# A change to a kernel

A Trainium2 kernel in Tile. Each change is traced through the code before it is run; then its result is given, and at the end why.

## The inputs

From the reference program:

~~~python
D_MODEL = 2048
BATCH = 1
SEQ = 512
DEPTH = 1
HEAD_DIM = 128
D_ATTN = D_MODEL // 2
N_ATTN_HEADS = D_ATTN // HEAD_DIM
D_GMLP = D_MODEL - D_ATTN
N_GMLP_HEADS = D_GMLP // HEAD_DIM
D_MIX = D_ATTN + D_GMLP
CHUNK = 128
Q_BLOCK = 128
D_FF = 4 * D_MODEL
D_IN_PROJ = 3 * D_ATTN + N_ATTN_HEADS + 2 * D_GMLP
EPS = 1e-6
kernel_name = "hymba_fox_gmlp_hybrid_block"
_first_inputs = setup_inputs
_narrow_inputs = setup_inputs
~~~

The reference program's inputs, by name, type and shape:

~~~text
x: float32 [1, 512, 2048]
norm_mix_g: float32 [1, 2048]
w_in: float32 [1, 2048, 5128]
b_f: float32 [1, 8]
gmlp_ln_g: float32 [1, 1024]
gmlp_ln_b: float32 [1, 1024]
w_s: float32 [1, 8, 128, 128]
b_s: float32 [1, 8, 128]
attn_out_g: float32 [1, 1024]
gmlp_out_g: float32 [1, 1024]
w_out: float32 [1, 2048, 2048]
norm_ffn_g: float32 [1, 2048]
w_ff1: float32 [1, 2048, 8192]
w_ff2: float32 [1, 8192, 2048]
norm_final_g: float32 [2048]
~~~

## The kernel

This version passes the check below. Parts that the changes do not touch are left out, as marked.

~~~python
# ... lines 1 to 4 stand in the diff
from concourse._compat import with_exitstack
F32 = mybir.dt.float32
F32R = mybir.dt.float32r
BF16 = mybir.dt.bfloat16
AF = mybir.ActivationFunctionType
ALU = mybir.AluOpType
AX = mybir.AxisListType
PE = mybir.EngineType.PE
P = 128
D = 2048
S = 512
NT = S // P
KT = D // P
DA = 1024
H = 8
DFF = 8192
NU = DFF // 512
EPS = 1e-6
GELU_C = math.sqrt(2.0 / math.pi)
GELU_B = 0.044715
MASKED = -1.0e30
G_MIX, G_OUT, G_FFN, B_S, B_F, G_LAST = 0, 16, 32, 48, 56, 57
AHEAD = 3
@with_exitstack
# ... lines 29 to 40 stand in the diff
    def s8(name, dtype=F32):
        return s8_pool.tile([P, 4, 512], dtype, tag="s8", name=name)
    def t2(name, dtype=F32):
        return t2_pool.tile([P, 512], dtype, tag="t2", name=name)
    def mm(name):
        return ps_mm.tile([P, 512], F32, tag="mm", name=name)
    def ax(name, which=0):
        return ps_ax.tile([P, 512], F32, tag=f"ax{which}", name=name)
    def f(ap):
        return ap.bitcast(F32)
    warm = t2("warm").bitcast(BF16)[:, 0:512]
    nc.vector.memset(warm, 0.0)
    nc.scalar.copy(sm.tile([P, 1], F32, tag="r", name="act_warm"), warm[:, 0:1])
    ident = const.tile([P, P], F32, name="ident")
    make_identity(nc, ident)
    ones_r = const.tile([P, P], F32R, name="ones_r")
    nc.gpsimd.memset(f(ones_r), 1.0)
    neg_half = const.tile([P, 1], F32, name="neg_half")
    nc.gpsimd.memset(neg_half, -0.5)
    one_col = const.tile([P, 1], F32, name="one_col")
    nc.gpsimd.memset(one_col, 1.0)
    mask = const.tile([P, P], F32, name="mask")
    nc.gpsimd.memset(mask, 0.0)
    nc.gpsimd.affine_select(out=mask, in_=mask, pattern=[[-1, P]], compare_op=ALU.is_ge,
                            fill=MASKED, base=0, channel_multiplier=1)
    cols = const.tile([P, 73], F32, name="cols")
    pwarm = ax("pwarm")
    for _ in range(12):
        nc.tensor.matmul(pwarm, lhsT=warm[:, 0:P], rhs=warm, start=True, stop=True)
    xh = [xs_pool.tile([P, 512], F32R, tag="xs", name=f"xh{k}") for k in range(KT)]
    xl = [xs_pool.tile([P, 512], F32R, tag="xs", name=f"xl{k}") for k in range(KT)]
    ss1 = const.tile([P, 512], F32, tag="ssum", name="ss1")
    xr = [s8(f"xr{c}") for c in range(4)]
    nc.scalar.dma_start(out=cols, in_=cols_in)
    def load_x(k, n, eng=None):
        (eng or nc.sync).dma_start(out=xr[k // 4][:, k % 4:k % 4 + n, :], in_=xT[k:k + n].rearrange("k p c -> p k c"))
    def split_x(k):
        t = xr[k // 4][:, k % 4, :]
        nc.scalar.copy(xh[k], t)
        nc.vector.tensor_tensor(xl[k], t, f(xh[k]), ALU.subtract)
    def square_x(k):
        t = xr[k // 4][:, k % 4, :]
        if k == 0:
            nc.scalar.activation(ss1, t, AF.Square)
        else:
            nc.scalar.activation(t, t, AF.Square)
            nc.gpsimd.tensor_tensor(ss1, ss1, t, ALU.add)
    def inv_root(dst, src, n, m, eps=EPS):
        nc.vector.tensor_scalar(dst, src, 1.0 / n, eps, ALU.mult, ALU.add)
        nc.gpsimd.tensor_tensor(dst, dst, neg_half[:, 0:1].broadcast_to([P, m]), ALU.pow)
    def sum_inv_root(r, ss, n, name):
        pr = ax(f"pr_{name}", 1)
        for tb in range(NT):
            nc.tensor.matmul(pr[:, tb:tb + 1], lhsT=ss[:, tb * P:(tb + 1) * P], rhs=one_col,
                             start=True, stop=True)
        inv_root(r, pr[:, 0:NT], n, NT)
    def spread_parts(r, name):
        dg, dh, dl = t2(f"dg_{name}"), t2(f"dh_{name}", F32R), t2(f"dl_{name}", F32R)
        for tb in range(NT):
            nc.vector.tensor_scalar(dg[:, tb * P:(tb + 1) * P], ident, r[:, tb:tb + 1], None, ALU.mult)
        nc.scalar.copy(dh, dg)
        nc.vector.tensor_tensor(dl, dg, f(dh), ALU.subtract)
        return dh, dl
    def spread(dst, dh, dl, name):
        pb = ax(f"pb_{name}", 1)
        nc.tensor.matmul(pb, lhsT=ones_r, rhs=dh, start=True, stop=False)
        nc.tensor.matmul(pb, lhsT=ones_r, rhs=dl, start=False, stop=True)
        nc.vector.tensor_copy(dst, pb)
    def mm3(ps, ah, al, bh, bl, start, stop):
        nc.tensor.matmul(ps, lhsT=ah, rhs=bh, start=start, stop=False)
        nc.tensor.matmul(ps, lhsT=ah, rhs=bl, start=False, stop=False)
        nc.tensor.matmul(ps, lhsT=al, rhs=bh, start=False, stop=stop)
    def split_w(raw, gcol, name, pool, tags):
        wh = pool.tile([P, 512], F32R, tag=tags[0], name=f"wh_{name}")
        wl = pool.tile([P, 512], F32R, tag=tags[1], name=f"wl_{name}")
        if gcol is None:
            nc.scalar.copy(wh, raw)
            nc.vector.tensor_tensor(wl, raw, f(wh), ALU.subtract)
        else:
            g = cols[:, gcol:gcol + 1]
            nc.scalar.activation(wh, raw, AF.Copy, scale=g)
            nc.vector.scalar_tensor_tensor(wl, raw, g, f(wh), ALU.mult, ALU.subtract)
        return wh, wl
    def load_pair(src, name, parts=1):
        raw = raw_pool.tile([P, 2, 512], F32, tag="raw", name=f"raw_{name}")
        flat = raw.rearrange("p a b -> p (a b)")
        for i in range(parts):
            c = slice(i * 1024 // parts, (i + 1) * 1024 // parts)
            nc.sync.dma_start(out=flat[:, c], in_=src[:, c])
        return raw
    units = []
    def unit(name, src, piece, nk, gcol, act, feature_major, done, pre=None, split=None, post=None):
        units.append(dict(name=name, src=src, piece=piece, nk=nk, gcol=gcol, act=act,
                          feature_major=feature_major, done=done, pre=pre, split=split,
                          post=post))
    tasks = []
    def start_task(gen, wait=1):
        tasks.append([wait, gen])
    def tick():
        for t in list(tasks):
            t[0] -= 1
            if t[0] <= 0:
                try:
                    t[0] = next(t[1])
                except StopIteration:
                    tasks.remove(t)
    def run_units():
        steps = [(u, k) for u in units for k in range(u["nk"])]
        ready, raws = {}, {}
        def prepare(i):
            u, k = steps[i]
            if u["pre"]:
                u["pre"](k)
            if k % 2 == 0:
                raws[0] = load_pair(u["src"][u["piece"] + k // 2], f"{u['name']}_{k}", 2 if u["pre"] and i == 0 else 1)
            if u["split"]:
                u["split"](k)
            ready[i] = split_w(raws[0][:, k % 2, :], None if u["gcol"] is None else u["gcol"] + k,
                               f"{u['name']}_{k}", w_pool, ("wh", "wl"))
            if u["post"]:
                u["post"](k)
        n = 0
        for i, (u, k) in enumerate(steps):
            while n < len(steps) and n <= i + AHEAD:
                prepare(n)
                n += 1
            if k == 0:
                u["ps"] = [mm(f"ps_{u['name']}_{m}") for m in range(4)]
            wh, wl = ready.pop(i)
            ah, al = u["act"](k)
            for m in range(4):
                c = slice(m * P, (m + 1) * P)
                first, last = k == 0, k == u["nk"] - 1
                if u["feature_major"]:
                    mm3(u["ps"][m], wh[:, c], wl[:, c], ah, al, first, last)
                else:
                    mm3(u["ps"][m], ah[:, c], al[:, c], wh, wl, first, last)
            if k == u["nk"] - 1:
                u["done"](u["ps"])
            tick()
        units.clear()
    def xact(k):
        return xh[k], xl[k]
    r1 = const.tile([P, NT], F32, name="r1")
    rB = const.tile([P, 512], F32, tag="rB", name="rB")
    def norm1_task():
        sum_inv_root(r1, ss1, D, "mix")
        parts = spread_parts(r1, "mix")
        yield 2
        spread(rB, *parts, "mix")
    v_half = {}
    def v_done(half):
        def done(ps):
            vh, vl = s8(f"vh{half}", F32R), s8(f"vl{half}", F32R)
            for tb in range(NT):
                r = r1[:, tb:tb + 1]
                nc.scalar.activation(vh[:, tb, :], ps[tb], AF.Copy, scale=r)
                nc.vector.scalar_tensor_tensor(vl[:, tb, :], ps[tb], r, f(vh[:, tb, :]), ALU.mult, ALU.subtract)
            v_half[half] = (vh, vl)
            if half == 0:
                gates()
        return done
    nFr = const.tile([P, 512], F32R, tag="nF", name="nFr")
    nFq = const.tile([P, NT, H], F32, name="nFq")
    gate = {}
    def gates_load():
        wf = t2("wf")[:, 0:P].rearrange("p (k c) -> p k c", c=H)
        nc.sync.dma_start(out=wf, in_=wf_in)
        gate["wf"], gate["wf2"] = wf, s8("wf2", F32R)
        nc.gpsimd.memset(gate["wf2"].bitcast(F32), 0.0)
        nc.gpsimd.memset(nFr.bitcast(F32), 0.0)
    def gates_prepare():
        wf_g = t2("wf_g")[:, 0:P].rearrange("p (k c) -> p k c", c=H)
        nc.vector.tensor_tensor(wf_g, gate["wf"], cols[:, 0:KT].unsqueeze(2).broadcast_to([P, KT, H]), ALU.mult)
        wf2_v = gate["wf2"].rearrange("p a b -> p (a b)").rearrange("p (k c) -> p k c", c=P)
        nc.scalar.copy(wf2_v[:, :, 0:H], wf_g)
        nc.vector.tensor_tensor(wf2_v[:, :, 32:32 + H], wf_g, f(wf2_v[:, :, 0:H]), ALU.subtract)
        gate["w"] = wf2_v
    def gates():
        pz = ax("pz")
        for k in range(KT):
            nc.tensor.matmul(pz, lhsT=gate["w"][:, k, :], rhs=xh[k], start=(k == 0), stop=False)
            nc.tensor.matmul(pz, lhsT=gate["w"][:, k, :], rhs=xl[k], start=False, stop=(k == KT - 1))
        start_task(gates_task(pz))
    def gates_task(pz):
        zf = t2("zf")
        nc.vector.tensor_copy(zf, pz)
        dup = t2("dup")[:, 0:P]
        nc.gpsimd.memset(dup, 0.0)
        for a in (0, 32):
            nc.vector.tensor_copy(dup[0:64, a:a + H], ident[0:64, 0:H])
            nc.vector.tensor_tensor(dup[0:64, a:a + H], dup[0:64, a:a + H], ident[0:64, 32:32 + H], ALU.add)
# ... lines 233 to 253 left out
        for tb in range(NT):
# ... lines 255 to 260 left out
    def qk_done(u):
        def done(ps):
            qkh, qkl = s8(f"qkh{u}", F32R), s8(f"qkl{u}", F32R)
            for m in range(4):
                t = t2(f"qkt{u}_{m}")
                nc.vector.scalar_tensor_tensor(t, ps[m], 1.0 / math.sqrt(128.0) if m < 2 else 1.0, rB,
                                               ALU.mult, ALU.mult)
                nc.scalar.copy(qkh[:, m, :], t)
                nc.vector.tensor_tensor(qkl[:, m, :], t, f(qkh[:, m, :]), ALU.subtract)
            qk[u] = (qkh, qkl)
            heads.append(2 * u)
            heads.append(2 * u + 1)
# ... lines 273 to 281 left out
    def head_task(h):
# ... lines 283 to 290 left out
        nFk, nFm = t2(f"nFk{h}"), t2(f"nFm{h}")
        nc.scalar.copy(nFk, pB)
        nc.vector.tensor_tensor(nFm.rearrange("p (t c) -> p t c", c=P), pB.rearrange("p (t c) -> p t c", c=P),
                                mask.unsqueeze(1).broadcast_to([P, NT, P]), ALU.add)
        p = {}
        def scores(qb):
            n = (qb + 1) * P
            q = slice(qb * P, n)
            pS = ax(f"pS{h}_{qb}")
            mm3(pS[:, 0:n], qkh[:, i, q], qkl[:, i, q], qkh[:, 2 + i, 0:n], qkl[:, 2 + i, 0:n], True, True)
            p[qb] = t2(f"p{h}_{qb}")
            mx = sm.tile([P, 2], F32, tag="mx", name=f"mx{h}_{qb}")
            m = mx[:, 0:1]
            if qb:
                nc.vector.tensor_tensor_reduce(p[qb][:, 0:qb * P], pS[:, 0:qb * P], nFk[:, 0:qb * P], 1.0, -3.0e38,
                                               ALU.add, ALU.max, accum_out=m)
            nc.vector.tensor_tensor_reduce(p[qb][:, q], pS[:, q], nFm[:, q], 1.0, m if qb else -3.0e38,
                                           ALU.add, ALU.max, accum_out=mx[:, 1:2])
            nFc = nFq[:, qb, h:h + 1]
            nc.vector.tensor_scalar(m, mx[:, 1:2], nFc, None, ALU.subtract)
            nc.vector.tensor_scalar(m, m, -1.0, nFc, ALU.mult, ALU.subtract)
            rs = sm.tile([P, 1], F32, tag="rs", name=f"rs{h}_{qb}")
            nc.scalar.activation(p[qb][:, 0:n], p[qb][:, 0:n], AF.Exp, bias=m, accum_out=rs)
            nc.vector.reciprocal(rs, rs)
            nc.vector.tensor_scalar(p[qb][:, 0:n], p[qb][:, 0:n], rs, None, ALU.mult)
        def transposes(qb):
            q = slice(qb * P, (qb + 1) * P)
            pT = ax(f"pT{h}_{qb}", 1)
            for kb in range(qb + 1):
                nc.tensor.transpose(pT[:, kb * P:(kb + 1) * P], p[qb][:, kb * P:(kb + 1) * P], ident)
            pTv = pT.rearrange("p (k c) -> p k c", c=P)[:, 0:qb + 1, :]
            nc.scalar.copy(pth[:, 0:qb + 1, q], pTv)
            nc.vector.tensor_tensor(ptl[:, 0:qb + 1, q], pTv, f(pth[:, 0:qb + 1, q]), ALU.subtract)
        scores(0)
        yield 1
        scores(1)
        yield 1
        scores(2)
        yield 1
        pth, ptl = s8(f"pth{h}", F32R), s8(f"ptl{h}", F32R)
        transposes(0)
        scores(3)
        yield 1
        transposes(1)
        yield 1
        transposes(2)
        yield 1
        transposes(3)
        yield 3
        vh, vl = v_half[h // 4]
        pO = ax(f"pO{h}", 1)
        for kb in range(NT):
            c = slice(kb * P, S)
            mm3(pO[:, c], vh[:, kb, hc], vl[:, kb, hc], pth[:, kb, c], ptl[:, kb, c], kb == 0, kb == NT - 1)
        if h % 4 == 0:
            attnT[h // 4] = s8(f"attnT{h // 4}")
        a = attnT[h // 4][:, h % 4, :]
        nc.scalar.copy(a, pO)
        if h == 0:
            attnT["ss"] = const.tile([P, 512], F32, tag="ssum", name="ssa")
            nc.gpsimd.tensor_tensor(attnT["ss"], a, a, ALU.mult)
        else:
            sq = t2(f"sqa{h}")
            nc.gpsimd.tensor_tensor(sq, a, a, ALU.mult)
            nc.gpsimd.tensor_tensor(attnT["ss"], attnT["ss"], sq, ALU.add)
        if h == H - 1:
            yield 3
            r = sm.tile([P, NT], F32, tag="rt", name="rt_attn")
            sum_inv_root(r, attnT["ss"], DA, "attn")
            parts = spread_parts(r, "attn")
            yield 5
            spread(rA, *parts, "attn")
    def attn_split_task():
        for c in range(2):
            attn_h[c], attn_l[c] = s8(f"ah{c}", F32R), s8(f"al{c}", F32R)
            for j in range(4):
                nc.scalar.copy(attn_h[c][:, j, :], attnT[c][:, j, :])
                nc.vector.tensor_tensor(attn_l[c][:, j, :], attnT[c][:, j, :], f(attn_h[c][:, j, :]), ALU.subtract)
                yield 1
    def gelu_take(ps, dst):
        for tb in range(NT):
            nc.scalar.activation(dst[:, tb, :], ps[tb], AF.Copy, scale=r1[:, tb:tb + 1])
    def gelu_twice(z, name):
        w = t2(f"w{name}")
        nc.scalar.activation(w, z, AF.Square)
        nc.vector.scalar_tensor_tensor(w, w, 1.0 / GELU_B, z, ALU.add, ALU.mult)
        nc.scalar.activation(w, w, AF.Tanh, scale=GELU_C * GELU_B)
        nc.vector.scalar_tensor_tensor(z, w, 1.0, z, ALU.add, ALU.mult)
    gv, gvh, gvl = {}, {}, {}
    bn = const.tile([P, NT, 2, 6], F32, name="bn")
    mv = const.tile([P, NT, 2], F32, name="mv")
    rstd = const.tile([P, NT], F32, name="rstd")
    gate_w = {}
    def spatial_weight(h):
        ws = sm.tile([P, P], F32, tag="sel", name=f"ws{h}", bufs=2)
        wsh = sm.tile([P, P], F32R, tag="wsh", name=f"wsh{h}", bufs=2)
        wsl = sm.tile([P, P], F32R, tag="wsl", name=f"wsl{h}", bufs=2)
# ... lines 388 to 390 left out
        nc.scalar.copy(wsh, ws)
        nc.vector.tensor_tensor(wsl, ws, f(wsh), ALU.subtract)
        gate_w[h] = wsh, wsl
    def zv_done(c):
        def done(ps):
            gv[c] = s8(f"gv{c}")
            gelu_take(ps, gv[c])
            start_task(zv_task(c))
        return done
    def zv_task(c):
        if c == 0:
            gate_w["ln"] = s8("ln")
            nc.scalar.dma_start(out=gate_w["ln"], in_=ln_in.broadcast_to([P, 4, 512]))
        for tb in range(NT):
            gelu_twice(gv[c][:, tb, :], f"zv{c}_{tb}")
            nc.vector.bn_stats(bn[:, tb, c, :], gv[c][:, tb, :])
            yield 1
# ... lines 408 to 410 left out
        for tb in range(NT):
            nc.vector.bn_aggr(mv[:, tb, :], bn[:, tb, :, :].rearrange("p a b -> p (a b)"))
        inv_root(rstd.unsqueeze(2), mv[:, :, 1:2], 1.0, NT, 4.0 * EPS)
        yield 1
        for cc in range(2):
            gvh[cc], gvl[cc] = s8(f"gvh{cc}", F32R), s8(f"gvl{cc}", F32R)
            for tb in range(NT):
                g = gv[cc][:, tb, :]
                nc.vector.scalar_tensor_tensor(g, g, mv[:, tb, 0:1], ln[:, cc, :], ALU.subtract, ALU.mult)
                nc.vector.scalar_tensor_tensor(g, g, rstd[:, tb:tb + 1], ln[:, 2 + cc, :], ALU.mult, ALU.add)
                nc.scalar.copy(gvh[cc][:, tb, :], g)
                nc.vector.tensor_tensor(gvl[cc][:, tb, :], g, f(gvh[cc][:, tb, :]), ALU.subtract)
                yield 1
    ssg = const.tile([P, NT, 2], F32, name="ssg")
    rg = const.tile([P, NT], F32, name="rg")
    rG = const.tile([P, 512], F32, tag="rB", name="rG")
    gm_h, gm_l = [None] * 2, [None] * 2
    def zu_done(c):
        def done(ps):
            u = s8(f"u{c}")
            gelu_take(ps, u)
            start_task(mix_task(c, u))
        return done
    def mix_task(c, u):
        def mix(j):
            h = 4 * c + j
            hc = slice(j * P, (j + 1) * P)
            pm = ax(f"pm{h}").rearrange("p (t c) -> p t c", c=P)
            wsh, wsl = gate_w[h]
            mm3(pm, wsh, wsl, gvh[c][:, :, hc], gvl[c][:, :, hc], True, True)
            nc.vector.scalar_tensor_tensor(u[:, :, hc], pm, cols[:, B_S + h:B_S + h + 1], u[:, :, hc],
                                           ALU.add, ALU.mult)
        def turn(j):
            if j == 0:
                gm_h[c], gm_l[c] = s8(f"gh{c}", F32R), s8(f"gl{c}", F32R)
            pg = ax(f"pg{c}_{j}", 1 - j % 2)
            for tb in range(NT):
                nc.tensor.transpose(pg[:, tb * P:(tb + 1) * P], u[:, tb, j * P:(j + 1) * P], ident)
            nc.scalar.copy(gm_h[c][:, j, :], pg)
            nc.vector.tensor_tensor(gm_l[c][:, j, :], pg, f(gm_h[c][:, j, :]), ALU.subtract)
        for tb in range(NT):
            gelu_twice(u[:, tb, :], f"zu{c}_{tb}")
            spatial_weight(4 * c + tb) if tb < 2 else None
            yield 1
        yield 2
        mix(0)
        spatial_weight(4 * c + 2)
        yield 1
        mix(1)
        spatial_weight(4 * c + 3)
        yield 2
        mix(2)
        yield 1
        mix(3)
        turn(0)
        if c == 0:
            start_task(attn_split_task())
        yield 2
        turn(1)
        yield 1
        turn(2)
        for tb in range(NT):
            nc.scalar.activation(t2(f"sqg{c}_{tb}"), u[:, tb, :], AF.Square, accum_out=ssg[:, tb, c:c + 1])
        if c == 1:
            nc.vector.tensor_reduce(rg, ssg, axis=AX.X, op=ALU.add)
            inv_root(rg, rg, DA, NT, 4.0 * EPS)
            parts = spread_parts(rg, "gm")
        yield 1
        turn(3)
        if c == 1:
            yield 4
# ... lines 482 to 488 stand in the diff
            if c != 2:
                oa[c] = s8(f"oa{c}")
            for m in range(4):
                k = 4 * c + m
                o = part[k] = t2(f"part{k}") if c == 2 else oa[c][:, m, :]
                nc.vector.tensor_tensor(o, ps[m], rA, ALU.mult)
                nc.gpsimd.tensor_tensor(o, o, f(xh[k]), ALU.add)
                nc.gpsimd.tensor_tensor(o, o, f(xl[k]), ALU.add)
        return done
    def g_done(c):
        def done(ps):
            if c == 2:
                oa[c] = s8(f"oa{c}")
# ... lines 502 to 613 stand in the diff
            load_x(1, 1, nc.scalar)
        elif k % 2 == 0:
            load_x(k, 2)
    def first_post(k):
        square_x(k)
        if k == 4:
            gates_load()
        if k == 12:
            gates_prepare()
        if k == KT - 1:
            start_task(norm1_task(), AHEAD)
    def in_unit(i, name, feature_major, done, *hooks):
        unit(name, win, 8 * i, KT, G_MIX, xact, feature_major, done, *hooks)
    in_unit(0, "v0", False, v_done(0), first_load, split_x, first_post)
    in_unit(1, "qk0", True, qk_done(0))
    in_unit(2, "qk1", True, qk_done(1))
    in_unit(3, "v1", False, v_done(1))
    in_unit(4, "qk2", True, qk_done(2))
    in_unit(5, "qk3", True, qk_done(3))
    in_unit(6, "zv0", False, zv_done(0))
    in_unit(7, "zv1", False, zv_done(1))
    in_unit(8, "zu0", False, zu_done(0))
    in_unit(9, "zu1", False, zu_done(1))
    def a_unit(c):
        unit(f"oa{c}", wout, 8 * c, 8, G_OUT,
             lambda k: (attn_h[k // 4][:, k % 4, :], attn_l[k // 4][:, k % 4, :]), True, a_done(c))
    def g_unit(c):
        unit(f"og{c}", wout, 8 * c + 4, 8, G_OUT + 8,
             lambda k: (gm_h[k // 4][:, k % 4, :], gm_l[k // 4][:, k % 4, :]), True, g_done(c))
    a_unit(0)
    a_unit(1)
    g_unit(0)
    g_unit(1)
    a_unit(2)
    a_unit(3)
# ... lines 649 to 669 stand in the diff
def kernel(**inputs):
    import numpy as _np
    import concourse.bacc as _bacc
    import concourse.tile as _tile
    from concourse import mybir as _mybir
    from concourse.bass_utils import run_bass_kernel_spmd as _run
    a = {k: _np.asarray(v) for k, v in inputs.items()}
    w_in = a["w_in"][0]
    z0 = 3 * DA + H
    order = [w_in[:, 2 * DA:2 * DA + 512]]
    for u in range(4):
        if u == 2:
            order.append(w_in[:, 2 * DA + 512:3 * DA])
        order += [w_in[:, 256 * u:256 * (u + 1)], w_in[:, DA + 256 * u:DA + 256 * (u + 1)]]
    order += [w_in[:, z0 + DA:z0 + 2 * DA], w_in[:, z0:z0 + DA]]
    columns = [a["norm_mix_g"][0], a["attn_out_g"][0], a["gmlp_out_g"][0], a["norm_ffn_g"][0], a["b_s"][0].reshape(-1)]
    forget = _np.zeros((1, P), a["b_f"].dtype)
    forget[0, 0:H] = forget[0, 32:32 + H] = a["b_f"][0]
    laid = {
        "xT": a["x"][0].T.reshape(KT, P, S),
        "win": _pieces(_np, _np.concatenate(order, axis=1)),
        "wf": w_in[:, 3 * DA:z0].reshape(KT, P, H).transpose(1, 0, 2),
        "wout": _pieces(_np, a["w_out"][0]),
        "w1": _pieces(_np, a["w_ff1"][0]),
        "w2": a["w_ff2"][0].reshape(NU, 2, 2, P, 4, 512).transpose(0, 4, 1, 3, 2, 5).reshape(-1, P, 1024),
        "cols": _np.concatenate([_np.concatenate(columns).reshape(56, P), forget, a["norm_final_g"].reshape(KT, P)]).T,
# ... lines 696 to 704 left out
    args.append(nc.dram_tensor("out_0_dram", (D, S), F32, kind="ExternalOutput").ap())
# ... lines 706 to 708 left out
    return _np.ascontiguousarray(r.results[0]["out_0_dram"].T).reshape(1, S, D)
~~~

## The check

Each version is built for the chip and then run in the instruction-level simulator with its race detector on. The run must end, and the outputs must be finite and agree with the reference within bounds. A version can fail by a data race, a semaphore race, a deadlock, NaN or inf, wrong values, a read of memory that it has not written, or a refusal by the build. The simulator fills memory that was never written with NaN and refuses most reads of bytes that still belong to an earlier tile. Tile gives a tile its slot at its first write; tiles of one tag take their slots in the order in which the code first writes them, while other ready work may be reordered; a deadlock over slots is found when the kernel is built.

## Change 1, to the kernel above

~~~diff
--- before.py
+++ after.py
@@ -1,4 +1,5 @@
 import math
+from contextlib import ExitStack
 import concourse.bass as bass
 from concourse import mybir
 from concourse.masks import make_identity
@@ -29,12 +30,16 @@
 def hybrid_block(ctx, tc, xT, win, wf_in, wout, w1, w2, cols_in, ln_in, ws_in, out):
     nc = tc.nc
     const = ctx.enter_context(tc.tile_pool(name="const", bufs=1))
-    xs_pool = ctx.enter_context(tc.tile_pool(name="xs_pool", bufs=32))
+    sm = ctx.enter_context(tc.tile_pool(name="sm", bufs=4))
     raw_pool = ctx.enter_context(tc.tile_pool(name="raw_pool", bufs=4))
-    w_pool = ctx.enter_context(tc.tile_pool(name="w_pool", bufs=4))
-    s8_pool = ctx.enter_context(tc.tile_pool(name="s8_pool", bufs=10))
-    t2_pool = ctx.enter_context(tc.tile_pool(name="t2_pool", bufs=8))
-    sm = ctx.enter_context(tc.tile_pool(name="sm", bufs=4))
+    dram = ctx.enter_context(tc.tile_pool(name="dram", bufs=1, space=bass.MemoryType.DRAM))
+    early = ExitStack()
+    def early_pool(name, bufs):
+        return early.enter_context(tc.tile_pool(name=name, bufs=bufs, reuse_waits="tile"))
+    w_pool = early_pool("w_pool", 4)
+    xs_pool = early_pool("xs_pool", 32)
+    s8_pool = early_pool("s8_pool", 10)
+    t2_pool = early_pool("t2_pool", 8)
     ps_mm = ctx.enter_context(tc.tile_pool(name="ps_mm", bufs=6, space=bass.MemoryType.PSUM))
     ps_ax = ctx.enter_context(tc.tile_pool(name="ps_ax", bufs=1, space=bass.MemoryType.PSUM))
     ctx.enter_context(tc.manual_schedule(engines={PE}))
@@ -482,7 +487,6 @@
             spread(rG, *parts, "gm")
     oa = {}
     ffn = {}
-    rF = const.tile([P, 512], F32, tag="rB", name="rF")
     part = {}
     def a_done(c):
         def done(ps):
@@ -502,112 +506,283 @@
             for m in range(4):
                 k = 4 * c + m
                 o, t = oa[c][:, m, :], t2(f"x2_{k}")
+                g = cols[:, G_FFN + k:G_FFN + k + 1]
                 nc.vector.tensor_tensor(t, ps[m], rG, ALU.mult)
                 nc.vector.tensor_tensor(o, part[k], t, ALU.add)
-                nc.scalar.copy(xh[k], o)
-                nc.vector.tensor_tensor(xl[k], o, f(xh[k]), ALU.subtract)
+                nc.scalar.activation(xh[k], o, AF.Copy, scale=g)
+                nc.vector.scalar_tensor_tensor(xl[k], o, g, f(xh[k]), ALU.mult, ALU.subtract)
                 if k == 0:
                     ffn["ss"] = const.tile([P, 512], F32, tag="ssum", name="ssf")
                     nc.scalar.activation(ffn["ss"], o, AF.Square)
                 else:
                     nc.scalar.activation(t, o, AF.Square)
                     nc.gpsimd.tensor_tensor(ffn["ss"], ffn["ss"], t, ALU.add)
+            start_task(turn_x2(c), 6)
             if c == 3:
                 start_task(norm2_task(), 6)
         return done
+    r2 = const.tile([P, NT], F32, name="r2")
+    x2d = [dram.tile([P, NT, 512], F32, name=f"x2d{c}") for c in range(4)]
+    def turn_x2(c):
+        for m in range(4):
+            xt = t2(f"x2t{c}_{m}")
+            pt = ax(f"px{c}_{m}", m % 2)
+            for tb in range(NT):
+                nc.tensor.transpose(pt[:, tb * P:(tb + 1) * P], oa[c][:, m, tb * P:(tb + 1) * P], ident)
+            nc.scalar.copy(xt, pt)
+            nc.sync.dma_start(out=x2d[c][:, :, m * P:(m + 1) * P], in_=xt.rearrange("p (t c) -> p t c", c=P))
+            yield 2
     def norm2_task():
         r = sm.tile([P, NT], F32, tag="rt", name="rt_ffn")
         sum_inv_root(r, ffn["ss"], D, "ffn")
-        parts = spread_parts(r, "ffn")
-        yield 4
-        spread(rF, *parts, "ffn")
-    sq2 = {}
+        nc.vector.tensor_tensor(r2, r, r, ALU.mult)
+        yield 1
+    NF = 7
+    A11, A12, A22, S1, S2, S3, S4 = range(NF)
+    fac = [dram.tile([NF, P, 1024], F32, name=f"fac{u}") for u in range(NU)]
     def f1_done(u):
         def done(ps):
-            sh, sl = s8(f"sh{u}", F32R), s8(f"sl{u}", F32R)
+            sq = s8(f"sq{u}")
             for m in range(4):
-                a = t2(f"a{u}_{m}")
-                nc.vector.scalar_tensor_tensor(a, ps[m], 0.0, rF, ALU.max, ALU.mult)
-                nc.scalar.activation(a, a, AF.Square)
-                nc.scalar.copy(sh[:, m, :], a)
-                nc.vector.tensor_tensor(sl[:, m, :], a, f(sh[:, m, :]), ALU.subtract)
-            sq2[u] = (sh, sl)
+                nc.scalar.activation(sq[:, m, :], ps[m], AF.Relu)
+                nc.scalar.activation(sq[:, m, :], sq[:, m, :], AF.Square)
+            start_task(factors_task(u, sq))
         return done
-    def f2_done(fb):
-        def done(ps):
-            for m in range(4):
-                a = oa[fb][:, m, :]
-                nc.vector.tensor_tensor(a, a, ps[m], ALU.add)
-        return done
-    def s_act(u):
-        return lambda k: (sq2[u][0][:, k, :], sq2[u][1][:, k, :])
-    def last_unit():
-        sh, sl = sq2[NU - 1]
-        n = S // 2
-        sums = const.tile([P, 512], F32, tag="ssum", name="ssl")
-        for half in range(2):
-            c = slice(half * n, (half + 1) * n)
-            ss, sq = sums[:, c], None
-            for fb in range(4):
-                for m in range(4):
-                    a, mc = oa[fb][:, m, c], slice(m * P, (m + 1) * P)
-                    ps = mm(f"psl_{half}_{fb}_{m}")[:, 0:n]
-                    for k in range(4):
-                        wh, wl = last_w[fb, k]
-                        mm3(ps, wh[:, mc], wl[:, mc], sh[:, k, c], sl[:, k, c], k == 0, k == 3)
-                    nc.vector.tensor_tensor(a, a, ps, ALU.add)
-                    if sq is not None:
-                        nc.vector.tensor_tensor(ss, ss, sq, ALU.add)
-                    if fb == 0 and m == 0:
-                        nc.scalar.activation(ss, a, AF.Square)
-                    else:
-                        sq = t2(f"sql{half}_{fb}_{m}")[:, 0:n]
-                        nc.scalar.activation(sq, a, AF.Square)
-                    g = cols[:, G_LAST + 4 * fb + m:G_LAST + 4 * fb + m + 1]
-                    nc.scalar.activation(a, a, AF.Copy, scale=g)
-                    tick()
-            start_task(last_norm(half, (ss, sq), c, n), 3)
+    def factors_task(u, sq):
+        def v(t):
+            return t.rearrange("p (j c) -> p j c", j=2)
+        a11, a21 = sq[:, 0:2, 0:256], sq[:, 0:2, 256:512]
+        a12, a22 = sq[:, 2:4, 0:256], sq[:, 2:4, 256:512]
+        s = s8(f"s{u}")
+        s1, s2, s3, s4 = (v(s[:, i, :]) for i in range(4))
+        form = [a11, a12, a22, s1, s2, s3, s4]
+        def put(i, n):
+            t = s8(f"fc{u}_{i}", F32R)
+            for k in range(n):
+                h, l = v(t[:, 2 * k, :]), v(t[:, 2 * k + 1, :])
+                nc.scalar.copy(h, form[i + k])
+                nc.vector.tensor_tensor(l, form[i + k], f(h), ALU.subtract)
+            nc.sync.dma_start(out=fac[u][i:i + n].rearrange("i p c -> p i c"),
+                              in_=f(t)[:, 0:2 * n, :].rearrange("p (i a) c -> p i (a c)", i=n))
+        nc.gpsimd.tensor_tensor(s1, a21, a22, ALU.add)
+        nc.gpsimd.tensor_tensor(s3, a11, a21, ALU.subtract)
+        yield 2
+        put(A11, 2)
+        yield 2
+        nc.gpsimd.tensor_tensor(s2, s1, a11, ALU.subtract)
+        nc.gpsimd.tensor_tensor(s4, a12, s2, ALU.subtract)
+        put(A22, 2)
+        yield 3
+        put(S2, 2)
+        yield 2
+        put(S4, 1)
+    def second_product():
+        def pool(name, bufs):
+            return ctx.enter_context(tc.tile_pool(name=name, bufs=bufs, reuse_waits="tile"))
+        acc_pool = pool("acc_pool", 1)
+        s_pool = pool("s_pool", 4)
+        y_pool = pool("y_pool", 6)
+        f_pool = pool("f_pool", NF)
+        raw2 = pool("raw2", 4)
+        tmp_pool = pool("tmp_pool", 1)
+        w2_pool = pool("w2_pool", 3)
+        acc = {(th, q): acc_pool.tile([P, 2, 512], F32, name=f"acc{th}{q}") for th in range(2) for q in range(4)}
+        NK = NU // 2
+        LAST = NK - 1
+        P1, P2, P3, P4, P5, P6, P7 = range(1, 8)
+        left = {P1: A11, P2: A12, P3: S4, P4: A22, P5: S1, P6: S2, P7: S3}
+        usual = (P1, P2, P6, P5, P7, P3, P4)
+        final = (P1, P2, P5, P6, P3, P7, P4)
+        units2 = [(kc, n) for kc in range(NK) for n in range(2)]
+        def order_of(x):
+            return final if units2[x] == (LAST, 1) else usual
+        groups = [(x, p, h) for x in range(len(units2)) for p in order_of(x) for h in range(2)]
+        raws, facs, ready = {}, {}, {}
+        def load(x, b, h):
+            if x >= len(units2):
+                return
+            kc, n = units2[x]
+            t = (raw_pool if h == 0 else raw2).tile([P, 2, 512], F32, tag="raw", name=f"raw{x}_{b}_{h}")
+            row, col = divmod(b, 2)
+            nc.sync.dma_start(out=t.rearrange("p a b -> p (a b)"), in_=w2[((2 * kc + h) * 4 + 2 * n + col) * 2 + row])
+            raws[x, b, h] = t.rearrange("p a b -> p (a b)")
+        B11, B12, B21, B22 = range(4)
+        def load_factor(kc, p):
+            if kc >= NK:
+                return
+            t = f_pool.tile([P, 2, 1024], F32R, tag="fac", name=f"fac{kc}_{p}")
+            for h in range(2):
+                nc.sync.dma_start(out=f(t)[:, h, :], in_=fac[2 * kc + h][left[p]])
+            facs[kc, p] = t
+        def prepare(i):
+            x, p, h = groups[i]
+            def raw(b):
+                return raws[x, b, h]
+            if (p == P6 and order_of(x) is usual) or (p == P5 and order_of(x) is final):
+                t2t = tmp_pool.tile([P, 1024], F32, tag=f"tmp{h}", name=f"tmp{x}_{h}")
+                nc.vector.tensor_tensor(raw(B11), raw(B12), raw(B11), ALU.subtract)
+                nc.vector.tensor_tensor(t2t, raw(B22), raw(B11), ALU.subtract)
+                raws[x, "t2", h] = t2t
+                nc.gpsimd.tensor_tensor(raw(B12), raw(B22), raw(B12), ALU.subtract)
+            src = {P1: B11, P2: B21, P3: B22, P4: B21, P5: B11, P6: "t2", P7: B12}[p]
+            if p == P4:
+                pass
+            s = raws[x, src, h]
+            wh = w2_pool.tile([P, 1024], F32R, tag="wh", name=f"wh{x}_{p}_{h}")
+            wl = w2_pool.tile([P, 1024], F32R, tag="wl", name=f"wl{x}_{p}_{h}")
+            nc.scalar.copy(wh, s)
+            nc.vector.tensor_tensor(wl, s, f(wh), ALU.subtract)
+            if p == P6:
+                nc.vector.tensor_tensor(raw(B21), raw(B21), raws[x, "t2", h], ALU.subtract)
+            ready[i] = wh, wl
+            freed = {P5: B11, P7: B12, P3: B22, P4: B21}.get(p)
+            if freed is not None:
+                nxt = {P5: B11, P7: B21, P3: B12, P4: B22}[p]
+                load(x + 1, nxt, h)
+        def take(bank, how):
+            for t in range(2):
+                how(t, bank[t])
+        def add_ps(c):
+            def how(t, ps):
+                nc.vector.tensor_tensor(acc[c][:, t, :], acc[c][:, t, :], ps, ALU.add)
+            return how
+        def keep(name):
+            s = s_pool.tile([P, 2, 512], F32, tag="s", name=name)
+            def how(t, ps):
+                nc.scalar.copy(s[:, t, :], ps)
+            return s, how
+        def add_kept(c, s, first, bank):
+            if first:
+                for t in range(2):
+                    nc.vector.tensor_tensor(acc[c][:, t, :], s[:, t, :], bank[t], ALU.add)
+            else:
+                take(bank, add_ps(c))
+                nc.gpsimd.tensor_tensor(acc[c], acc[c], s, ALU.add)
+        sums = const.tile([P, NT, 4], F32, name="sums")
+        rl = const.tile([P, NT], F32, name="rl")
+        def load_x2(th, q):
+            t = y_pool.tile([P, 2, 512], F32, tag="y", name=f"x2l{th}{q}")
+            nc.sync.dma_start(out=t, in_=x2d[q][:, 2 * th:2 * th + 2, :])
+            return t
+        def settle(th, q, x2l):
+            a = acc[th, q]
+            for t in range(2):
+                tb = 2 * th + t
+                nc.vector.scalar_tensor_tensor(a[:, t, :], a[:, t, :], r2[:, tb:tb + 1], x2l[:, t, :],
+                                               ALU.mult, ALU.add)
+                nc.scalar.activation(x2l[:, t, :], a[:, t, :], AF.Square, accum_out=sums[:, tb, q:q + 1])
+        def finish(th):
+            tbs = slice(2 * th, 2 * th + 2)
+            r = rl[:, tbs]
+            nc.vector.tensor_reduce(r, sums[:, tbs, :], axis=AX.X, op=ALU.add)
+            inv_root(r, r, D, 2)
+            for q in range(4):
+                for t in range(2):
+                    e = nc.vector if t == 0 else nc.gpsimd
+                    e.tensor_scalar(acc[th, q][:, t, :], acc[th, q][:, t, :], rl[:, 2 * th + t:2 * th + t + 1], None, ALU.mult)
+            yield 3
+            for q in range(4):
+                y = y_pool.tile([P, 4, 256], F32, tag="y", name=f"y{th}{q}")
+                for jj in range(2):
+                    ps = mm(f"pt{th}{q}{jj}")
+                    for j in range(2):
+                        for t in range(2):
+                            c = 2 * jj + j
+                            nc.tensor.transpose(ps[:, j * 256 + t * P:j * 256 + (t + 1) * P],
+                                                acc[th, q][:, t, c * P:(c + 1) * P], ident)
+                    for j in range(2):
+                        k = 4 * q + 2 * jj + j
+                        g = cols[:, G_LAST + k:G_LAST + k + 1]
+                        d = y[:, 2 * jj + j, :]
+                        if j:
+                            nc.vector.tensor_scalar(d, ps[:, 256:512], g, None, ALU.mult)
+                        else:
+                            nc.scalar.activation(d, ps[:, 0:256], AF.Copy, scale=g)
+                nc.sync.dma_start(out=out[q * 512:(q + 1) * 512, th * 256:(th + 1) * 256].rearrange("(m p) c -> p m c", p=P),
+                                  in_=y)
+                if q == 1:
+                    yield 1
+        banks, kept = {}, {}
+        def evacuate(x, p):
+            kc, n = units2[x]
+            first, end = kc == 0, kc == LAST
+            o = order_of(x)
+            name = f"{x}_{p}"
+            lo, hi = 2 * n, 2 * n + 1
+            X, Y, Z = banks["X"], banks.get("Y"), banks.get("Z")
+            def done(c):
+                if end:
+                    settle(*c, x2_for[c])
+            if p == P1:
+                kept[1], how = keep(f"k1_{x}")
+                take(X, how)
+                if end:
+                    for c in ((0, lo), (0, hi), (1, hi), (1, lo)):
+                        x2_for[c] = load_x2(*c)
+            elif p == P2:
+                add_kept((0, lo), kept[1], first, Y)
+                done((0, lo))
+            elif p == P6:
+                kept[2], how = keep(f"k2_{x}")
+                take(X, how)
+            elif p == P5:
+                kept[5], how = keep(f"k5_{x}")
+                take(Z, how)
+            elif p == P7:
+                add_kept((1, hi), kept[5], first, X)
+                if o is final:
+                    take(X, add_ps((1, lo)))
+                done((1, hi))
+            elif p == P3:
+                add_kept((0, hi), kept[2], first, Z)
+                done((0, hi))
+                if o is final:
+                    start_task(finish(0), 1)
+            elif p == P4:
+                b = banks["W"] if o is final else X
+                if first:
+                    take(b, lambda t, ps: nc.scalar.copy(acc[1, lo][:, t, :], ps))
+                else:
+                    take(b, add_ps((1, lo)))
+                done((1, lo))
+                if o is final:
+                    start_task(finish(1), 1)
+        x2_for = {}
+        for p in usual:
+            load_factor(0, p)
+            if p in (P1, P2, P6, P5):
+                for h in range(2):
+                    load(0, {P1: B11, P2: B21, P6: B12, P5: B22}[p], h)
+        n_ready = 0
+        for i, (x, p, h) in enumerate(groups):
+            while n_ready < len(groups) and n_ready <= i + 2:
+                prepare(n_ready)
+                n_ready += 1
+            kc, n = units2[x]
+            chain = {P1: "X", P6: "X", P7: "X", P4: "X", P2: "Y", P5: "Z", P3: "Z"}[p]
+            new = p in (P1, P2, P5)
+            if p == P4 and order_of(x) is final:
+                chain, new = "W", True
+            if h == 0 and new:
+                banks[chain] = [mm(f"b{chain}{x}_{t}") for t in range(2)]
+            wh, wl = ready.pop(i)
+            a = facs[kc, p]
+            for j in range(2):
+                for t in range(2):
+                    c = slice(j * 256 + t * P, j * 256 + (t + 1) * P)
+                    ah, al = a[:, h, c], a[:, h, 512 + j * 256 + t * P:512 + j * 256 + (t + 1) * P]
+                    bh, bl = wh[:, j * 512:(j + 1) * 512], wl[:, j * 512:(j + 1) * 512]
+                    start, stop = new and h == 0 and j == 0, h == 1 and j == 1
+                    for w, (l, r) in enumerate(((ah, bh), (ah, bl), (al, bh))):
+                        nc.tensor.matmul(banks[chain][t], lhsT=l, rhs=r, start=start and w == 0,
+                                         stop=stop and w == 2, skip_group_check=True)
+            if h == 1:
+                evacuate(x, p)
+                if n == 1:
+                    load_factor(kc + 1, p)
+            tick()
         while tasks:
             tick()
-    def last_norm(half, squares, c, n):
-        nt = n // P
-        pr = ax(f"pr_last{half}", 0)
-        for j in range(nt):
-            for i, ss in enumerate(squares):
-                nc.tensor.matmul(pr[:, j:j + 1], lhsT=ss[:, j * P:(j + 1) * P], rhs=one_col,
-                                 start=(i == 0), stop=(i == 1))
-        r = sm.tile([P, NT], F32, tag="rt", name=f"rt_last{half}")[:, 0:nt]
-        inv_root(r, pr[:, 0:nt], D, nt)
-        dg = t2(f"dg_last{half}")[:, 0:n]
-        for j in range(nt):
-            nc.vector.tensor_scalar(dg[:, j * P:(j + 1) * P], ident, r[:, j:j + 1], None, ALU.mult)
-        yield 3
-        pb = ax(f"pb_last{half}", 1)[:, 0:n]
-        nc.tensor.matmul(pb, lhsT=f(ones_r), rhs=dg, start=True, stop=True)
-        rT = t2(f"rT{half}")[:, 0:n]
-        nc.scalar.copy(rT, pb)
-        for fb in range(4):
-            split = 3 if half else 2
-            for e, ms in ((nc.vector, slice(0, split)), (nc.gpsimd, slice(split, 4))):
-                a = oa[fb][:, ms, c]
-                row = pb if half and e is nc.vector else rT
-                e.tensor_tensor(a, a, row.unsqueeze(1).broadcast_to([P, ms.stop - ms.start, n]), ALU.mult)
-            parts = 2 if half and fb == 3 else 1
-            for i in range(parts):
-                w = 4 // parts
-                rows = slice(fb * 512 + i * w * P, fb * 512 + (i + 1) * w * P)
-                nc.sync.dma_start(out=out[rows, c].rearrange("(m p) c -> p m c", p=P),
-                                  in_=oa[fb][:, i * w:(i + 1) * w, c])
-            yield 2
-    last_w = {}
-    def last_weights_task():
-        for kp in range(2):
-            for fb in range(4):
-                raw = load_pair(w2[((NU - 1) * 4 + fb) * 2 + kp], f"last{fb}_{kp}")
-                for kk in range(2):
-                    last_w[fb, 2 * kp + kk] = split_w(raw[:, kk, :], None, f"last{fb}_{2 * kp + kk}",
-                                                      xs_pool, ("xs", "xs"))
-                yield 1
     def first_load(k):
         if k == 0:
             load_x(0, 1)
@@ -649,21 +824,15 @@
     g_unit(2)
     g_unit(3)
     def f1_unit(u):
-        unit(f"f{u}", w1, 8 * u, KT, G_FFN, xact, True, f1_done(u))
-    def f2_unit(u):
-        for fb in range(4):
-            unit(f"g{u}_{fb}", w2, (4 * u + fb) * 2, 4, None, s_act(u), True, f2_done(fb))
-    f1_unit(0)
-    for u in range(1, NU):
+        unit(f"f{u}", w1, 8 * u, KT, None, xact, True, f1_done(u))
+    for u in range(NU):
         f1_unit(u)
-        if u < NU - 1:
-            f2_unit(u - 1)
     start_task(attention_task())
     run_units()
-    start_task(last_weights_task())
-    f2_unit(NU - 2)
-    run_units()
-    last_unit()
+    while tasks:
+        tick()
+    early.close()
+    second_product()
 def _pieces(np, w):
     k, c = w.shape
     return w.reshape(k // 256, 2, P, c // 512, 512).transpose(3, 0, 2, 1, 4).reshape(-1, P, 1024)
~~~

### Trace

1. Hunks in order.
   - Import of `ExitStack`.
   - Pools: `sm` moves up. A DRAM pool is added. `w_pool`, `xs_pool`, `s8_pool` and `t2_pool` go into `early` with `reuse_waits="tile"`.
   - `rF` is dropped (tag "rB").
   - `g_done` scales `xh`/`xl` by g and starts `turn_x2`, which uses tags t2, ax0, ax1 and the `x2d` tiles.
   - `norm2_task` now yields `r2`.
   - `f1_done` and `factors_task` write `fac` through s8 tiles.
   - `second_product` replaces the f2 units and `last_unit`. It has seven new pools, six mm banks, and `sums`/`rl` in const.
   - The tail drains tasks, closes `early` and runs `second_product`.

2. Does pulling the norm out of relu² hold? `nc.scalar.activation(xh[k], o, AF.Copy, scale=g)` gives g·x2 and f1 uses gcol None, so PSUM holds W1ᵀ(g·x2). The norm factor r is positive and per token, so relu(r·z)² = r²·relu(z)². `r2 = r*r` has token partitions and one column per tb, and `settle` uses `r2[:, tb:tb+1]` on token-major `acc`. `ffn["ss"]` squares `o`, which is not scaled by g. `oa[c]` keeps the unscaled residual. The algebra agrees.

3. Is `x2d` laid out as it is read? `turn_x2(c)` transposes `oa[c][:, m, tb block]` into `pt[:, tb block]`, giving token partitions and 128 features, stored at `x2d[c][:, :, m*P:(m+1)*P]`. `load_x2` reads `x2d[q][:, 2*th:2*th+2, :]`, and `settle` takes tb = 2·th+t. All four m are written before `early.close()`, because `while tasks: tick()` precedes it.

4. Can the t2 or s8 slots jam around the wout units? `turn_x2(0)` starts with wait 6 at the end of g0. It fires at g1 k=4, k=6 and a2 k=0, k=2; `turn_x2(1)` fires at a2 k=4, k=6 and a3 k=0, k=2. The four `part` tiles hold 4 of 8 t2 slots until `g_done(2)`. Each `xt` frees with its DMA and each `x2_k` after its add, so four slots turn over. For s8 at a2: attn 4, gm 4, oa0 and oa1 make 10. oa2 is deferred to `g_done(2)`, after attn has been read, and early release of oa0 only helps. `px` alternates ax0 and ax1, and each is evacuated by `nc.scalar.copy(xt, pt)` without needing later PE work.

5. Factor contents for one u: a11 is features m 0:2, tokens 0:256; a21 is tokens 256:512; a12 and a22 are m 2:4. s1=a21+a22, s3=a11−a21, s2=s1−a11, s4=a12−s2. `put(A11,2)` stores rows 0,1; `put(A22,2)` rows 2,3 (a22, s1); `put(S2,2)` rows 4,5 (s2, s3); `put(S4,1)` row 6. `range(NF)` names the same rows, so all seven rows are written. Each row is h (512) then l (512), and the reader takes `a[:, h, c]` and `512 + ...`. Slots: sq, s and four fc make six of ten. The yields total nine ticks against 16 per unit, so tasks do not pile up; the last one is drained.

6. Is the right operand the same block order? The host lays w2 as (u, fb, kp, P, kk, 512). `((2*kc+h)*4 + 2*n+col)*2+row` picks u=2kc+h, fb=2n+col, kp=row. B21=2 gives row 1, col 0. The inner half j matches kk, and features 256·kp + 128·kk match sq's m. Correct.

7. The seven products. At P6 (usual): B11 becomes B12−B11 = T1, t2t = B22−T1 = T2, B12 becomes B22−B12 = T3; after P6's split, B21 becomes B21−T2 = −T4. P1 read raw B11 and P2 raw B21 earlier in the code. In the final order the same T's are made at P5, where `order_of(x) is final`, and B21 changes at P6, still before P4. Question: is the sign of P4 right? C21 = U3 − a22·T4 = U3 + a22·(−T4), so adding is right.

8. Bank chains, usual order. X: P1, +P6, +P7, +P4. Y: P2. Z: P5, +P3. k1=P1, C11=k1+Y. k2=P1+P6, k5=P5. C22=X+k5 after P7. C12=k2+Z after P3. C21=X after P4. All match Winograd. In the final order, P7 adds X to both (1,hi) and (1,lo), then W adds P4 alone; the sum is the same. `start` is true only for the first matmul into each new bank. By the Trainium skill's PSUM page, a matmul without `first_mm` adds where the bit is set, `last_mm` changes nothing, and a synchronised read of a partial sum mid-group is allowed. So resuming X after the `stop` of P1 adds correctly. The evacuation against the next write of that bank is a tracked dependency between engines.

9. mm slots: X, Y, Z take six. The next X needs two slots, and Y was freed at P2. The next Y takes Z's, freed at P3; the next Z takes X's, freed at P4. In the last unit, W takes Y's slots. `finish(0)` starts at P3 h=1, yields 3, and transposes after P4 h=0: four banks, with X free since P7 and Z since P3. No wait looks forward.

10. raw slots: four per h. Prepare of P5, P7, P3, P4 frees B11, B12, B22, B21 and loads next B11, B21, B12, B22, one for one. Next P6 needs B12 and B22, loaded by then. w2: `n_ready <= i + 2` holds three tiles against three slots. Factors: seven tiles, each reloaded after its n=1 use. `tmp{h}` is dead before the next unit. s: at most two live of four in code order. y: four x2 loads, then four more after the first are settled, then y tiles; six suffice. The sync queue only waits on work emitted earlier.

11. Space. The early pools hold 16+64+80+16 = 176 KiB. The new ones hold acc 32, s 16, y 24, f 56, raw2 16, tmp 8, w2 24 = 176 KiB, which is 180224 bytes on both sides. Const grows by `r2`, `sums` and `rl`, about 128 bytes. Some const lines are left out, so the full total cannot be formed. `acc`, `x2d` and `fac` have bufs=1 and no tag; for `acc` distinct names must give distinct tags. If a shared tag were used for `acc`, a deadlock would follow; the printed lines give distinct names.

12. Legality and first writes. `load_factor` DMAs fp32 to fp32 through `f(t)`, so HWDGE needs no cast; values were rounded on the way into `fc`. The gpsimd operations in `finish`, `add_kept` and `prepare` touch SBUF only. PSUM readers are scalar and vector, and each vector operation has one PSUM tensor. `acc` is first written when kc==0 for all four quadrants (P2, P7, P3, P4). `sums` gets every (tb,q) that a `finish` reads before that `finish`, since n=0 settles q 0,1 and n=1 settles q 2,3.

13. Output: `ps[:, j*256+t*P]` holds feature block 2jj+j and tokens t; `y[:, 2jj+j, :]` goes to `out[q*512.., th*256..]`. The g index is 4q+2jj+j. Correct.

14. Weighing: no fault was followed to failure. The riskiest new access is the new pools over the bytes of `early`. It rests on `reuse_waits="tile"` and on the drain `while tasks: tick()` before `early.close()`. The remaining risks are untagged names and a tight const total. The forecast is a pass.

Verdict before the run: it passes the check (chance of passing: 77 in 100).

### Result

The version passed the check. It also gave the right result on a Trainium2 chip.

## Why change 1 passed

A near version deadlocked:

~~~text
DeadlockException: Deadlock detected!
Tile x2t0_5003 (needed by I-5009, InstTensorCopy from kernel.py::532) is waiting for a slot of tag 's8' of pool 's8_pool' (bufs=10); all of that tag's slots are held by ah0_4179, ah1_4286, al0_4180, al1_4287, gh0_4154, gh1_4578, gl0_4155, gl1_4579, oa0_4517, oa1_4730.
Tile px0_2_5116 (needed by I-5117, InstMatmult from kernel.py::531) is waiting for a slot of tag 'ax0' of pool 'ps_ax' (bufs=1); all of that tag's slots are held by px0_0_5004.
[cut]
~~~

From that version to this one:

~~~diff
--- before.py
+++ after.py
@@ -525,12 +525,12 @@
     x2d = [dram.tile([P, NT, 512], F32, name=f"x2d{c}") for c in range(4)]
     def turn_x2(c):
-        xt = s8(f"x2t{c}")
         for m in range(4):
+            xt = t2(f"x2t{c}_{m}")
             pt = ax(f"px{c}_{m}", m % 2)
             for tb in range(NT):
                 nc.tensor.transpose(pt[:, tb * P:(tb + 1) * P], oa[c][:, m, tb * P:(tb + 1) * P], ident)
-            nc.scalar.copy(xt[:, :, m * P:(m + 1) * P], pt.rearrange("p (t c) -> p t c", c=P))
+            nc.scalar.copy(xt, pt)
+            nc.sync.dma_start(out=x2d[c][:, :, m * P:(m + 1) * P], in_=xt.rearrange("p (t c) -> p t c", c=P))
             yield 2
-        nc.sync.dma_start(out=x2d[c], in_=xt)
     def norm2_task():
         r = sm.tile([P, NT], F32, tag="rt", name="rt_ffn")
~~~

The tightest place is `turn_x2(0)`, which starts while the wout units still hold every s8 slot. Its first pass is at g1 k=4, later ones at g1 k=6, a2 k=0 and a2 k=2. The settling line is ``xt = t2(f"x2t{c}_{m}")``, with the store moved inside the m loop: each 2 KiB tile comes from the eight t2 slots and is free again after its own DMA.

The near version wrote ``xt = s8(f"x2t{c}")``. Its message lists all ten s8 holders: ah0, ah1, al0, al1, gh0, gh1, gl0, gl1, oa0, oa1. The copy I-5009 needs an eleventh slot, so px0_0 is never evacuated. The transpose I-5117 into px0_2 then waits for `ax0`, which has bufs=1.

The message is cut. Likely the cycle closes because PE keeps code order under `manual_schedule(engines={PE})`: the a3 matmuls that last read ah and al, and the g3 ones that last read gh and gl, stand behind that transpose. oa0 waits on the turn itself, and oa1 on `turn_x2(1)`, which comes later.

With t2 the copy needs no s8 slot, px0_0 is freed and PE goes on. The deciding rule, that a tile waits for a slot of its tag, shows in the message.

The trace in hindsight. Step 4 decided it: "attn 4, gm 4, oa0 and oa1 make 10" is the holder list of the near version's message, and it placed `xt` in t2, where slots turn over. Steps 5, 10 and 11 recount: nine ticks, six s8 tiles, 176 KiB on both sides. Step 11 rested on left-out const lines and on untagged names giving distinct tags; the pass settles both. Step 14 named the reuse of the `early` bytes as riskiest; the run found no fault there, and the tighter place was step 4's.

To carry over. When a task started in the middle of a unit sequence takes a new tile, count the live holders of that tag at the task's first write, and check whether any holder is released only by PE work queued behind the task's own next matmul.
